# A change to a kernel

A Trainium2 kernel in raw Bass. Each change is traced through the code before it is run; then its result is given, and at the end why.

## The inputs

From the reference program:

~~~python
D_MODEL = 1024
BATCH = 1
SEQ = 1024
DEPTH = 2
D_CONV = 512
CONV_WIDTH = 31
N_HEADS = 8
D_HEAD_OUT = 64
D_ATTN = N_HEADS * D_HEAD_OUT
D_MIX = D_CONV + D_ATTN
Q_LORA = 256
KV_LORA = 128
N_IDX_HEADS = 8
D_IDX = 64
TOPK_MAX = 256
N_BUCKETS = 32
MAX_DISTANCE = 128
Q_BLOCK = 128
EPS = 1e-6
SPLIT_SIZES = (D_CONV, D_CONV, D_CONV, Q_LORA, KV_LORA, D_IDX, N_IDX_HEADS, D_ATTN)
D_IN_PROJ = sum(SPLIT_SIZES)
DEPTH_2 = 1
D_RG = D_MODEL
RG_BLOCK_W = 256
RG_BLOCKS = D_RG // RG_BLOCK_W
CONV_W = 4
RG_C = 8.0
HG_EXPAND = 128
HG_HEADS = D_MODEL // HG_EXPAND
HG_DK = HG_EXPAND
HG_DV = D_MODEL // HG_HEADS
HG_CHUNK = 32
F_MIN = 1e-30
D_FF = 4 * D_MODEL
NORM_EPS = 1e-6
SPLIT_SIZES_2 = (D_RG, D_RG, HG_HEADS * HG_DK, HG_HEADS * HG_DK, HG_HEADS * HG_DV, HG_HEADS * HG_DV, D_MODEL, D_MODEL)
D_IN = sum(SPLIT_SIZES_2)
SPLIT_POINTS = tuple(np.cumsum(SPLIT_SIZES_2)[:-1].tolist())
_drawn_inputs = setup_inputs
def setup_inputs(seed=0):
    out = dict(first_inputs(seed))
    for name, value in second_inputs(seed + 1).items():
        if name != "x":
            out[name + "_2"] = value
    return out
def setup_inputs(seed=0):
    import zlib
    import numpy as np
    out = dict(_drawn_inputs(seed))
    spreads = {}
    factors = {'conv_b': 2.841,
     'conv_ln_b': 3.891,
     'q_norm_g': 3.692,
     'norm_mix_2': 3.859,
     'b_r_2': 55.567,
     'b_i_2': 28.669,
     'hg_norm_2': 23.253,
     'norm_mlp_2': 12.406,
     'norm_final_2': 7.409,
     'conv_b_2': 5.228}
    for name, (base, spread) in spreads.items():
        noise = np.random.default_rng([zlib.crc32(name.encode()), seed]).standard_normal(out[name].shape)
        drawn = base * np.exp(spread * noise) if base else spread * noise
        out[name] = __import__('jax').numpy.asarray(drawn.astype(out[name].dtype))
    for name, factor in factors.items():
        out[name] = (out[name] * factor).astype(out[name].dtype)
    return out
~~~

## The kernel

This version passes the check below. Parts that the changes do not touch are left out, as marked.

~~~python
from contextlib import ExitStack
import concourse.bass as bass
import concourse.mybir as mybir
import numpy as np
F32, BF16, I32 = mybir.dt.float32, mybir.dt.bfloat16, mybir.dt.int32
ALU, ACT, AX = mybir.AluOpType, mybir.ActivationFunctionType, mybir.AxisListType
P = 128
T = 1024
NT = T // P
D = 1024
KT = D // P
LAYERS = 2
# ... lines 13 to 15 left out
EPS = 1e-6
NEG = -3.0e38
# ... lines 18 to 24 stand in the diff
CHUNKS += [(2, f"o{j}") for j in range(4)]
MLP = [("up", 0)] + [c for j in range(1, 16) for c in (("up", j), ("dn", j - 1))] + [("dn", 15)]
CHUNKS += [(2, f"{c}{j}") for c, j in MLP]
CHUNK_AT = {c: n for n, c in enumerate(CHUNKS)}
# ... lines 29 to 40 left out
    big = 16 + (np.log(nf / np.float32(16)) / np.float32(np.log(8.0)) * np.float32(16)).astype(np.int32)
# ... lines 42 to 57 left out
def build(nc, ap, events):
    ctx = ExitStack()
    with ctx:
# ... lines 61 to 63 left out
        s_act_setup = ctx.enter_context(nc.semaphore("act_setup"))
# ... lines 65 to 70 left out
        s_conv_act = ctx.enter_context(nc.semaphore("conv_act"))
        s_conv_dve = ctx.enter_context(nc.semaphore("conv_dve"))
        s_diag = ctx.enter_context(nc.semaphore("diag"))
        s_dve_setup = ctx.enter_context(nc.semaphore("dve_setup"))
        s_dve_step = ctx.enter_context(nc.semaphore("dve_step"))
        s_fin = ctx.enter_context(nc.semaphore("fin"))
        s_g_in = [ctx.enter_context(nc.semaphore(f"g_in{i}")) for i in range(2)]
        s_g_out = [ctx.enter_context(nc.semaphore(f"g_out{i}")) for i in range(4)]
        s_gemm = ctx.enter_context(nc.semaphore("gemm"))
        s_gp_in = ctx.enter_context(nc.semaphore("gp_in"))
        s_gr_in = [ctx.enter_context(nc.semaphore(f"gr_in{i}")) for i in range(2)]
        s_hf = ctx.enter_context(nc.semaphore("hf"))
        s_hgrn = ctx.enter_context(nc.semaphore("hgrn"))
        s_hgrn_act = ctx.enter_context(nc.semaphore("hgrn_act"))
        s_hgrn_dve = ctx.enter_context(nc.semaphore("hgrn_dve"))
        s_hot_in = ctx.enter_context(nc.semaphore("hot_in"))
        s_ht_hi = ctx.enter_context(nc.semaphore("ht_hi"))
        s_ht_lo = ctx.enter_context(nc.semaphore("ht_lo"))
        s_latent_act = ctx.enter_context(nc.semaphore("latent_act"))
        s_latent_dve = ctx.enter_context(nc.semaphore("latent_dve"))
        s_lmax = ctx.enter_context(nc.semaphore("lmax"))
# ... lines 92 to 94 left out
        s_ot_lo = ctx.enter_context(nc.semaphore("ot_lo"))
# ... lines 96 to 98 left out
        s_pt_lo = ctx.enter_context(nc.semaphore("pt_lo"))
        s_qt_hi = ctx.enter_context(nc.semaphore("qt_hi"))
        s_qt_lo = ctx.enter_context(nc.semaphore("qt_lo"))
        s_r2 = ctx.enter_context(nc.semaphore("r2"))
        s_read_act = ctx.enter_context(nc.semaphore("read_act"))
        s_relb_in = ctx.enter_context(nc.semaphore("relb_in"))
        s_relu = ctx.enter_context(nc.semaphore("relu"))
# ... lines 106 to 110 left out
        s_sq = ctx.enter_context(nc.semaphore("sq"))
        s_rb_out = ctx.enter_context(nc.semaphore("rb_out"))
        s_toep_in = ctx.enter_context(nc.semaphore("toep_in"))
        s_turn = ctx.enter_context(nc.semaphore("turn"))
# ... lines 115 to 117 left out
        s_w_split = ctx.enter_context(nc.semaphore("w_split"))
        s_weigh = ctx.enter_context(nc.semaphore("weigh"))
        s_x_in = [ctx.enter_context(nc.semaphore(f"x_in{i}")) for i in range(8)]
        s_x_old = [ctx.enter_context(nc.semaphore(f"x_old{i}")) for i in range(2)]
        s_x_out = [ctx.enter_context(nc.semaphore(f"x_out{i}")) for i in range(2)]
        s_x_sum = ctx.enter_context(nc.semaphore("x_sum"))
# ... lines 124 to 134 stand in the diff
        def mark(sem, *what, by=1):
            counts[sem.name] = counts.get(sem.name, 0) + by
            assert (sem.name, *what) not in seen, (sem.name, what)
            seen[(sem.name, *what)] = counts[sem.name]
            return by
        def also(sem, *what):
            seen[(sem.name, *what)] = counts[sem.name]
        def when(sem, *what):
            return events[(sem.name, *what)] if events else 1
# ... lines 144 to 156 left out
        ht_hi = sb("ht_hi", [P, KT, T], BF16)
        ht_lo = sb("ht_lo", [P, KT, T], BF16)
        AR = (nc.sbuf_usable_end - nc.sbuf_base) // 4 - 32
        arena = sb("arena", [P, AR])
# ... lines 161 to 168 left out
        def bf(at, n):
            return fl(at, n // 2).bitcast(BF16)
        def psum(name, shape):
            return ctx.enter_context(nc.psum_tensor(name, shape, F32))
        big = [psum("big0", [P, 1024]), psum("big1", [P, 1024])]
# ... lines 174 to 179 left out
        def take(pe, pool, *what):
            n = turns.get(pool, 0) % len(pools[pool])
            turns[pool] = turns.get(pool, 0) + 1
            before = last_use.get((pool, n))
            if before and events:
                sem, value = events[("read", *before)]
                pe.wait_ge(sems[sem], value)
            last_use[(pool, n)] = what
            slot[what] = n
            return pools[pool][n]
        def freed(sem, *what):
            seen[("read", *what)] = (sem.name, counts[sem.name])
        def tile(pool, *what):
            return pools[pool][slot[what]]
        def mm3(pe, out, a, b, start, stop):
            (ah, al), (bh, bl) = a, b
            pe.matmul(out, ah, bh, start=start, stop=False)
            pe.matmul(out, ah, bl, start=False, stop=False)
            return pe.matmul(out, al, bh, start=False, stop=stop)
        def chunk(l, name, kt):
            n = CHUNK_AT[(l, name)] % RING
            return [w[:, n, :].rearrange("p (k c) -> p k c", k=kt) for w in (w_hi, w_lo)]
        def v_(name, i, n=1):
            return vec[:, VEC[name] + i:VEC[name] + i + n]
        hT = (ht_hi, ht_lo)
        AP_ = ap
        DIAG = [diag[:, 0, :], diag[:, 1, :]]
        TP = T + TAPS - 1
        X_TOK = fl(0, 8192).rearrange("p (t d) -> p t d", t=NT)
        A_CONV = fl(0, 4 * TP).rearrange("p (c t) -> p c t", c=4)
        ACC = fl(4 * TP, 4096).rearrange("p (c t) -> p c t", c=4)
        at = 4 * TP + 4096
# ... lines 212 to 225 left out
        PB = [fl(at, 1024), fl(at + 1024, 1024)]
# ... lines 227 to 231 left out
        RBC = fl(at, 1024)
        at += 1024
        HF = [fl(at, 512), fl(at + 512, 512)]
        at += 1024
        OT = [[bf(at, 128), bf(at + 64, 128)], [bf(at + 128, 128), bf(at + 192, 128)]]
# ... lines 237 to 246 stand in the diff
        GB = [fl(at - 256 - 1024 - 1024 - 2048 - 4224 - 4096 + 1024 * i, 1024) for i in range(4)]
        cb = RBC.rearrange("p (k m) -> p k m", k=KT)
        GPR = HFW
        GLD = [HFW, RBC]
        def mask_of(tb):
            return causal[:, P:2 * P] if tb == 0 else causal[:, :] if tb == 1 else score[tb]
        def s_(at, n=1):
            return small[:, at:at + n]
# ... lines 255 to 261 stand in the diff
        at = 8192 + 2054
        XC = [fl(at + 1024 * c, 1024) for c in range(2)]
        XS = [bf(at + 2048, 2048).rearrange("p (k t) -> p k t", k=2), bf(at + 3072, 2048).rearrange("p (k t) -> p k t", k=2)]
# ... lines 265 to 285 left out
        FINISH = (10, 11)
        hsteps = [(c, st) for c in range(2) for st in ["diag"] + list(range(7)) + ["tr", "ds", "o", "ss"]]
# ... lines 288 to 294 stand in the diff
        @block.sync
        def _(sp):
# ... lines 297 to 310 left out
            for i in range(NT):
# ... lines 312 to 319 left out
                if i == 4:
                    sp.wait_ge(s_rb_out, when(s_rb_out))
                    sp.dma_start(TOEP, bass.AP(AP_["rb"].tensor, 0, [[1, P], [384, NH], [1, 2 * P]])).then_inc(s_toep_in, mark(s_toep_in, by=16))
            for n in range(RING):
                weights(n)
            for l in range(LAYERS):
# ... lines 326 to 334 stand in the diff
                            sp.wait_ge(s_conv_dve, when(s_conv_dve, "yc_lo", 0, 3))
                            sp.dma_start(GPR, AP_["g_post"][0:1, :].partition_broadcast(P)).then_inc(s_gp_in, mark(s_gp_in, 0, by=16))
                        ada(i)
                    sp.wait_ge(s_dve_setup, when(s_dve_setup, "gate_row", 0))
                    sp.dma_start(GPR, AP_["g_post"][1:2, :].partition_broadcast(P)).then_inc(s_gp_in, mark(s_gp_in, 1, by=16))
# ... lines 340 to 382 left out
        def _(pe):
            def gemm_f(l, name, ct, key, rhs=hT, kts=KT, cols=None, pool="big", cw=256, N=T):
                w = chunk(l, name, CH // cw)
                g = take(pe, pool, *key)
                c0 = ct * P if cols is None else cols[0]
                m = P if cols is None else cols[1] - cols[0]
                for half in range(N // 512):
                    for k in range(kts):
                        ins = mm3(pe, g[0:m, half * 512:(half + 1) * 512], [x[:, k, c0:c0 + m] for x in w],
                                  [x[:, k, half * 512:(half + 1) * 512] for x in rhs], k == 0, k == kts - 1)
                ins.then_inc(s_gemm, mark(s_gemm, *key))
            def chunk_used(l, name, sem):
                seen[("used", CHUNK_AT[(l, name)])] = (sem.name, counts[sem.name])
# ... lines 396 to 417 left out
            def transpose_x(l):
                for half in range(2):
                    for j in range(4):
                        pe.wait_ge(s_xn, when(s_xn, l, half * 4 + j))
                    for kp in range(4):
                        g = take(pe, "big", "hx", l, half, kp)
                        for kk in range(2):
                            for j in range(4):
                                k = 2 * kp + kk
# ... lines 427 to 432 stand in the diff
                    for j, s in enumerate(srcs):
                        ins = pe.matmul(g[:, half * 512:(half + 1) * 512], ones, s[:, half * 512:(half + 1) * 512],
                                        start=j == 0, stop=j == len(srcs) - 1)
                ins.then_inc(s_gemm, mark(s_gemm, *key))
            def out_proj(l, yT):
                for c in range(4):
                    pe.wait_ge(s_w_split, when(s_w_split, CHUNK_AT[(l, f"o{c}")]))
                    w = chunk(l, f"o{c}", KT)
                    for tp in range(4):
                        g = take(pe, "big", "y", l, c, tp)
                        for j in range(2):
                            t0 = (2 * tp + j) * P
                            for k in range(KT):
                                ins = mm3(pe, g[:, j * 512:j * 512 + 256], [x[:, k, t0:t0 + P] for x in yT],
                                          [x[:, k, :] for x in w], k == 0, k == KT - 1)
                        ins.then_inc(s_gemm, mark(s_gemm, "y", l, c, tp))
                    chunk_used(l, f"o{c}", s_gemm)
# ... lines 450 to 456 left out
            for l in range(LAYERS):
# ... lines 458 to 464 left out
                pe.wait_ge(s_w_split, when(s_w_split, CHUNK_AT[(l, "cq")]))
                gemm_f(l, "cq", 0, ("cq", l, 0))
                gemm_f(l, "cq", 1, ("cq", l, 1))
                chunk_used(l, "cq", s_gemm)
                pe.wait_ge(s_w_split, when(s_w_split, CHUNK_AT[(l, "kvk")]))
# ... lines 470 to 482 stand in the diff
                ones_sum(("kvs", l), [HFW])
                pe.wait_ge(s_w_split, when(s_w_split, CHUNK_AT[(l, "qi")]))
                w = chunk(l, "qi", 1)
                g = take(pe, "t", "wi", l)
# ... lines 487 to 512 left out
                for tb in range(2, NT):
                    N = (tb + 1) * P
                    for h in range(NH):
                        g = take(pe, "big", "s", l, tb, h)
                        r0 = (h % 2) * 64
                        for c0 in range(0, N, 512):
                            c1 = min(N, c0 + 512)
# ... lines 520 to 525 stand in the diff
                    gemm_f(l, "pw2", n, ("pw2", l, n), rhs=LN_T, kts=4, cw=512)
                chunk_used(l, "pw2", s_gemm)
                if l == 0:
                    pe.wait_ge(s_dve_setup, when(s_dve_setup, "cb"))
# ... lines 530 to 535 stand in the diff
                pe.wait_ge(s_latent_dve, when(s_latent_dve, "kvtok_lo", l))
                steps = [(tb, h) for tb in range(NT) for h in range(NH)]
                def queries(tb):
                    g = take(pe, "big", "qt", l, tb)
# ... lines 540 to 544 left out
                def logits(tb, h):
                    N = (tb + 1) * P
# ... lines 547 to 580 left out
                for i in range(n + 5):
# ... lines 582 to 590 left out
                        values(*steps[i - 5], g)
                    if 1 <= i <= n:
# ... lines 593 to 601 stand in the diff
                for c in ("xa", "f", "q"):
                    pe.wait_ge(s_w_split, when(s_w_split, CHUNK_AT[(2, f"{c}{b}")]))
                    gemm_f(2, f"{c}{b}", 0, (c, b, 0))
                    gemm_f(2, f"{c}{b}", 1, (c, b, 1))
# ... lines 606 to 608 left out
                for tp in range(4):
                    g = take(pe, "big", "v", b, tp)
                    for j in range(2):
                        t0 = (2 * tp + j) * P
# ... lines 613 to 617 left out
                def hgrn(c, st):
                    key = (b, c, st)
                    v = VT[:, :, c * P:(c + 1) * P]
                    if st == "diag":
                        pe.wait_ge(s_read_act, when(s_read_act, "q", b, c))
                        pe.wait_ge(s_hgrn_dve, when(s_hgrn_dve, "kf0", b, c))
                        for half in range(2):
                            g = take(pe, "t", "hs", *key, half)
                            for s in range(4):
                                t0 = (half * 4 + s) * P
                                ins = pe.matmul(g[:, s * P:(s + 1) * P], KF[c][:, t0:t0 + P], QE[c][:, t0:t0 + P], start=True, stop=True)
                            ins.then_inc(s_hgrn, mark(s_hgrn, *key, half))
                    elif st == "tr":
                        pe.wait_ge(s_hgrn_dve, when(s_hgrn_dve, "lvl", b, c, 6))
                        for half in range(2):
                            g = take(pe, "t", "hs", *key, half)
                            for s in range(4):
                                t0 = (half * 4 + s) * P
# ... lines 636 to 711 left out
        def _(act):
            def tok_norm(l, i, src, col_ssq, col_rstd, name):
                act.activation(HFW, src, ACT.Square, accum_out=s_(col_ssq + i)).then_inc(s_sq, mark(s_sq, name, l, i))
                act.wait_ge(s_sq, when(s_sq, name, l, i))
                act.activation(s_(col_rstd + i), s_(col_ssq + i), ACT.Sqrt, scale=1.0 / D, bias=s_(S_EPS)).then_inc(s_rms, mark(s_rms, name, l, i))
# ... lines 717 to 729 left out
            for l in range(LAYERS):
# ... lines 731 to 742 left out
                    act.activation(A_CONV[:, ct, TAPS - 1:TP], tile("big", "uv", l, ct)[:, :], ACT.Copy).then_inc(s_read_act, mark(s_read_act, "uv", l, ct))
                    freed(s_read_act, "uv", l, ct)
                    act.wait_ge(s_gemm, when(s_gemm, "ug", l, ct))
                    act.activation(ACC[:, ct, :], tile("big", "ug", l, ct)[:, :], ACT.Sigmoid).then_inc(s_read_act, mark(s_read_act, "ug", l, ct))
# ... lines 747 to 751 left out
                    g = tile("big", "cq", l, k)
# ... lines 753 to 758 left out
                act.activation(RAW, tile("big", "kv", l)[:, :], ACT.Copy).then_inc(s_latent_act, mark(s_latent_act, "kv_raw", l))
                act.activation(HFW, tile("big", "kv", l)[:, :], ACT.Square).then_inc(s_latent_act, mark(s_latent_act, "kv_sq", l))
                freed(s_latent_act, "kv", l)
                act.wait_ge(s_gemm, when(s_gemm, "ki", l))
                act.activation(RB, tile("big", "ki", l)[:, :], ACT.Copy).then_inc(s_latent_act, mark(s_latent_act, "ki_raw", l))
                act.activation(KID[0], tile("big", "ki", l)[:, :], ACT.Copy).then_inc(s_latent_act, mark(s_latent_act, "ki_hi", l))
                freed(s_latent_act, "ki", l)
                if l == 0:
                    act.wait_ge(s_ada_used, when(s_ada_used, 31))
# ... lines 768 to 781 stand in the diff
                freed(s_latent_act, "cqs", l)
                act.wait_ge(s_gemm, when(s_gemm, "kvs", l))
                act.activation(SQ[:, 0:T], tile("big", "kvs", l)[:, :], ACT.Sqrt, scale=1.0 / 128, bias=s_(S_EPS)).then_inc(s_latent_act, mark(s_latent_act, "kv_rms", l))
                freed(s_latent_act, "kvs", l)
                for k in range(2):
                    act.wait_ge(s_latent_dve, when(s_latent_dve, "cq_n", l, k))
                    act.activation(CQ[0][:, k, :], CQ_RAW[:, k, :], ACT.Copy).then_inc(s_latent_act, mark(s_latent_act, "cq_hi", l, k))
                act.wait_ge(s_latent_dve, when(s_latent_dve, "kv_n", l))
                act.activation(KVT[0], RAW, ACT.Copy).then_inc(s_latent_act, mark(s_latent_act, "kvt_hi", l))
                act.wait_ge(s_gemm, when(s_gemm, "kvtok", l))
                act.activation(KVK[0], tile("big", "kvtok", l)[:, :].rearrange("p (s c) -> p s c", s=NT), ACT.Copy).then_inc(s_latent_act, mark(s_latent_act, "kvtok_hi", l))
# ... lines 793 to 799 stand in the diff
                    act.activation(A_CONV_SQ[:, c, :], ACC[:, c, :], ACT.Square).then_inc(s_conv_act, mark(s_conv_act, "ln_sq", l, c))
                also(s_conv_act, "ln_sq", l)
                act.wait_ge(s_gemm, when(s_gemm, "var", l))
                act.activation(RBC, tile("big", "var", l)[:, :], ACT.Sqrt, scale=1.0 / DC, bias=s_(S_EPS)).then_inc(s_conv_act, mark(s_conv_act, "ln_rms", l))
# ... lines 804 to 812 left out
                for i, (tb, h) in enumerate(steps):
                    N = (tb + 1) * P
                    act.wait_ge(s_gemm, when(s_gemm, "s", l, tb, h))
                    if i >= 2:
# ... lines 817 to 826 stand in the diff
                    act.activation(ht_hi[:, n, :], GLD[n % 2], ACT.Copy).then_inc(s_conv_act, mark(s_conv_act, "yc_hi", l, n))
# ... lines 828 to 833 stand in the diff
                def queries(tb):
                    act.wait_ge(s_gemm, when(s_gemm, "qt", l, tb))
                    if tb >= 2:
                        act.wait_ge(s_gemm, when(s_gemm, "lg", l, tb - 2, NH - 1))
                    act.activation(QT[tb % 2][0], tile("big", "qt", l, tb)[:, :].rearrange("p (h t) -> p h t", h=NH), ACT.Copy,
                                   scale=float(P) ** (-0.5)).then_inc(s_qt_hi, mark(s_qt_hi, l, tb))
                queries(0)
                for i in range(n + 7):
                    if i < n and steps[i][1] == 0:
# ... lines 843 to 848 stand in the diff
                        for q0 in range(0, tb + 1, 4):
                            m = min(tb + 1, q0 + 4) - q0
                            act.wait_ge(s_turn, when(s_turn, "pt", l, tb, h, q0))
# ... lines 852 to 860 left out
                    if i < n:
                        tb, h = steps[i]
                        N = (tb + 1) * P
                        act.wait_ge(s_nmx, when(s_nmx, l, tb, h))
                        act.activation(PB[h % 2][:, 0:N], PB[h % 2][:, 0:N], ACT.Exp, bias=s_(S_NMX + h % 2), accum_out=s_(S_SUM + h % 2)).then_inc(s_prob, mark(s_prob, l, tb, h))
                        if h == 3 and tb < NT - 1:
                            queries(tb + 1)
                    if i >= 7 and steps[i - 7][1] % 2 == 1:
# ... lines 869 to 888 stand in the diff
                        act.wait_ge(s_hf, when(s_hf, l, half, k))
                        act.activation(ht_hi[:, k, half * 512:(half + 1) * 512], HF[k % 2], ACT.Copy).then_inc(s_ht_hi, mark(s_ht_hi, l, half, k))
            def evac(out, func, *key, **kw):
                act.wait_ge(s_gemm, when(s_gemm, *key))
                act.activation(out, tile("big", *key)[:, :], func, **kw).then_inc(s_read_act, mark(s_read_act, *key))
# ... lines 894 to 912 left out
                    g = tile("big", "f", b, c)
# ... lines 914 to 926 left out
                    act.activation(VT[:, 2 * tp:2 * tp + 2, :], tile("big", "v", b, tp)[:, :].rearrange("p (j c) -> p j c", j=2)[:, :, 0:256], ACT.Copy).then_inc(s_hgrn_act, mark(s_hgrn_act, "v_in", b, tp))
# ... lines 928 to 1017 left out
        def _(dve):
            steps_ = [0]
            def step(ins):
                steps_[0] += 1
                ins.then_inc(s_dve_step, 1)
                dve.wait_ge(s_dve_step, steps_[0])
# ... lines 1024 to 1030 left out
                step(dve.tensor_reduce(s_(S_T, 16), tile("big", "ada", l)[:, 0:128].rearrange("p (n k) -> p n k", k=8), AX.X, ALU.add))
# ... lines 1032 to 1040 left out
                step(dve.tensor_tensor(gate_row[:, l, :], gate_row[:, l, :], tile("big", "gate", l)[:, :], ALU.add))
# ... lines 1042 to 1053 left out
                        g = tile("big", "hx", l, half, kp)
# ... lines 1055 to 1071 left out
            for l in range(LAYERS):
# ... lines 1073 to 1106 left out
                freed(s_latent_dve, "wi", l)
                dve.wait_ge(s_latent_act, when(s_latent_act, "kvtok_hi", l))
                dve.tensor_tensor(KVK[1], tile("big", "kvtok", l)[:, :].rearrange("p (s c) -> p s c", s=NT), KVK[0], ALU.subtract).then_inc(s_latent_dve, mark(s_latent_dve, "kvtok_lo", l))
                freed(s_latent_dve, "kvtok", l)
# ... lines 1111 to 1117 stand in the diff
                for c in range(4):
                    dve.scalar_tensor_tensor(ACC[:, c, :], tile("big", "mean", l)[:, :], -1.0 / DC, ACC[:, c, :], ALU.mult, ALU.add).then_inc(s_conv_dve, mark(s_conv_dve, "ln_c", l, c))
                freed(s_conv_dve, "mean", l)
                dve.wait_ge(s_conv_act, when(s_conv_act, "ln_rms", l))
# ... lines 1122 to 1125 left out
                    dve.tensor_tensor(ACC[:, c, :], ACC[:, c, :], RBC, ALU.mult).then_inc(s_conv_dve, mark(s_conv_dve, "ln_z", l, c))
# ... lines 1127 to 1132 left out
                for i, (tb, h) in enumerate(steps):
                    N = (tb + 1) * P
                    w = s_(S_W + tb * 8 + h)
                    dve.wait_ge(s_relu, when(s_relu, l, i))
                    if h == 0:
# ... lines 1138 to 1140 left out
                        dve.tensor_scalar(score[tb], PB[i % 2][:, 0:N], w, None, ALU.mult).then_inc(s_acc, mark(s_acc, l, i))
                        dve.wait_ge(s_acc, when(s_acc, l, i))
                        step(dve.tensor_tensor(score[tb][:, N - P:N], score[tb][:, N - P:N], causal[:, P:2 * P], ALU.add))
                    else:
# ... lines 1145 to 1183 stand in the diff
                    count(lambda j: fbits[:, j:j + 1].bitcast(F32))
                    step(dve.tensor_scalar(hit, cnt, TOPK - 0.5, None, ALU.is_ge))
# ... lines 1186 to 1189 left out
                for j, tb in enumerate(TBS):
                    N = (tb + 1) * P
                    thr = fbits[:, j:j + 1].bitcast(F32)
                    eq, run = PB[0][:, 0:N], PB[1][:, 0:N]
                    step(dve.tensor_scalar(eq, score[tb], thr, None, ALU.is_equal))
                    step(dve.tensor_tensor_scan(run, eq, eq, 0.0, ALU.add, ALU.max))
                    step(dve.scalar_tensor_tensor(eq, run, s_(S_KEEP + j), eq, ALU.is_le, ALU.mult))
                    step(dve.scalar_tensor_tensor(eq, score[tb], thr, eq, ALU.is_gt, ALU.add))
                    step(dve.tensor_scalar(score[tb], eq, -1.0, -NEG, ALU.add, ALU.mult))
                steps = [(tb, h) for tb in range(NT) for h in range(NH)]
                n = len(steps)
                def queries(tb):
                    dve.wait_ge(s_qt_hi, when(s_qt_hi, l, tb))
                    dve.scalar_tensor_tensor(QT[tb % 2][1], tile("big", "qt", l, tb)[:, :].rearrange("p (h t) -> p h t", h=NH), float(P) ** (-0.5),
                                             QT[tb % 2][0], ALU.mult, ALU.subtract).then_inc(s_qt_lo, mark(s_qt_lo, l, tb))
                    freed(s_qt_lo, "qt", l, tb)
                queries(0)
                for i in range(n + 8):
# ... lines 1208 to 1212 left out
                    if i < n:
                        tb, h = steps[i]
                        N = (tb + 1) * P
# ... lines 1216 to 1218 left out
                        dve.tensor_tensor_reduce(PB[h % 2][:, 0:N], tile("big", "lg", l, tb, h)[:, 0:N], mask_of(tb), 1.0, NEG, ALU.add, ALU.max,
                                                 s_(S_NMX + h % 2)).then_inc(s_lmax, mark(s_lmax, l, tb, h))
# ... lines 1221 to 1238 left out
                    if 6 <= i < n + 6:
# ... lines 1240 to 1243 left out
                        if i >= 10 and h % 2 == 0:
                            before = steps[i - 10]
                            dve.wait_ge(s_ya_lo, when(s_ya_lo, l, before[0], before[1] // 2))
                        dve.tensor_tensor(YF[r0:r0 + 64, h // 2 % 2, :], tile("o", "o", l, i - 1)[r0:r0 + 64, P:2 * P], GR[tb % 2][r0:r0 + 64, h // 2, :], ALU.mult).then_inc(s_ya, mark(s_ya, l, tb, h))
                        freed(s_ya, "o", l, i - 1)
                    if 8 <= i and steps[i - 8][1] % 2 == 1:
# ... lines 1250 to 1261 stand in the diff
            dve.tensor_tensor(LB, v_("lb", 0, 8), v_("lb", 0, 8), ALU.subtract).then_inc(s_dve_setup, mark(s_dve_setup, "lb_d"))
            dve.wait_ge(s_act_setup, when(s_act_setup, "lam_exp"))
            step(dve.tensor_scalar(Z2, E_, 2.0, None, ALU.add))
# ... lines 1265 to 1413 left out
                    dve.tensor_tensor(x, x, tile("big", "y", 2, c, tp)[:, :].rearrange("p (j c) -> p j c", j=2)[:, :, 0:256], ALU.add).then_inc(s_x_y, mark(s_x_y, c, tp))
# ... lines 1415 to 1434 left out
                        dve.tensor_tensor(XR[:, t, :], XR[:, t, :], tile("big", "dn", j, t)[:, :], ALU.add).then_inc(s_x_sum, mark(s_x_sum, j, t))
# ... lines 1436 to 1445 left out
def pack(inputs):
    f = {k: np.asarray(v) for k, v in inputs.items()}
    w = np.zeros((len(CHUNKS), P, CH), np.float32)
    def put(l, name, *parts):
        at = 0
        for a in parts:
            a = a.reshape(-1, P, a.shape[-1]).transpose(1, 0, 2)
            k = a.shape[1]
            w[CHUNK_AT[(l, name)]].reshape(P, k, -1)[:, :, at:at + a.shape[2]] = a
            at += a.shape[2]
    for l in range(LAYERS):
        wi = f["w_in"][l]
# ... lines 1458 to 1464 stand in the diff
        q[:, 0:1024] = f["w_qidx"][l].reshape(2, P, 512).transpose(1, 0, 2).reshape(P, 1024)
        q[:, 1024:1088] = wi[:, 1984:1992].reshape(KT, P, 8).transpose(1, 0, 2).reshape(P, 64)
        put(l, "uq", f["w_uq"][l])
        w[CHUNK_AT[(l, "uv")]][:, 0:512] = f["w_uv"][l].transpose(1, 0, 2).reshape(P, 512)
# ... lines 1469 to 1485 left out
def pack_2(f, put, w):
    wi = f["w_in_2"][0]
    at = {c: i * D for i, c in enumerate(["xa", "ga", "q", "f", "v", "gg", "ma", "mb"])}
# ... lines 1489 to 1497 left out
def kernel(**inputs):
# ... lines 1499 to 1502 left out
    for _ in range(2):
# ... lines 1504 to 1508 left out
        ap["gs"] = nc.dram_tensor("gs", (8, P, T), F32, kind="Internal").ap()
# ... lines 1510 to 1512 left out
~~~

## The check

Each version is built for the chip and then run in the instruction-level simulator with its race detector on. The run must end, and the outputs must be finite and agree with the reference within bounds. A version can fail by a data race, a semaphore race, a deadlock, NaN or inf, wrong values, a read of memory that it has not written, or a refusal by the build. The simulator fills memory that was never written with NaN and refuses most reads of bytes that still belong to an earlier tile.

## Change 1, to the kernel above

~~~diff
--- before.py
+++ after.py
@@ -18,7 +18,8 @@
 CH = 2048
 RING = 3
 DC = 512
-L_CHUNKS = ["u0", "u1", "u2", "u3", "cq", "kvk", "g0", "g1", "g2", "g3", "qi", "uq", "uv", "pw2", "o0", "o1", "o2", "o3"]
+L_CHUNKS = ["u0", "u1", "u2", "u3", "cq", "kvk", "g0", "g1", "qi", "g2", "g3", "pw2", "oc0", "oc1",
+            "uq", "uv", "oa0", "oa1"]
 B_CHUNKS = ["xa", "f", "q", "v", "ri", "ga", "ma", "gg", "mb"]
 CHUNKS = [(l, c) for l in range(LAYERS) for c in L_CHUNKS]
 CHUNKS += [(2, f"{c}{b}") for b in range(4) for c in B_CHUNKS]
@@ -124,11 +125,12 @@
         s_x_y = ctx.enter_context(nc.semaphore("x_y"))
         s_xn = ctx.enter_context(nc.semaphore("xn"))
         s_xnew = ctx.enter_context(nc.semaphore("xnew"))
+        s_y_half = ctx.enter_context(nc.semaphore("y_half"))
         s_y_tok = ctx.enter_context(nc.semaphore("y_tok"))
         s_ya = ctx.enter_context(nc.semaphore("ya"))
         s_ya_hi = ctx.enter_context(nc.semaphore("ya_hi"))
         s_ya_lo = ctx.enter_context(nc.semaphore("ya_lo"))
-        readers = (s_act_setup, s_conv_act, s_conv_dve, s_dve_setup, s_dve_step, s_gemm, s_hf, s_hgrn_act, s_hgrn_dve, s_latent_act, s_latent_dve, s_lmax, s_ot_lo, s_pt_lo, s_qt_lo, s_read_act, s_relu, s_weigh, s_x_sum, s_x_y, s_y_tok, s_ya)
+        readers = (s_act_setup, s_conv_act, s_conv_dve, s_dve_setup, s_dve_step, s_gemm, s_hf, s_hgrn_act, s_hgrn_dve, s_latent_act, s_latent_dve, s_lmax, s_ot_lo, s_pt_lo, s_qt_lo, s_read_act, s_relu, s_weigh, s_x_sum, s_x_y, s_y_half, s_y_tok, s_ya)
         sems = {s.name: s for s in readers}
         counts = {}
         seen = {}
@@ -237,10 +239,14 @@
         at += 256
         B1_END = at
         assert B1_END <= tail
+        TBS = range(2, NT)
         sc_at = [0, 0]
         for tb in range(2, NT):
             sc_at.append(sc_at[-1] + (0 if tb == 2 else tb * P))
         score = [None, None] + [SC[:, sc_at[tb]:sc_at[tb] + (tb + 1) * P] for tb in range(2, NT)]
+        is_over = [None, None, bf(at - 256, 3 * P)]
+        for tb in range(3, NT):
+            is_over.append(bf(at - 256 - 1024 - 1024 - 2048 + (sc_at[tb] - 3 * P) // 2, (tb + 1) * P))
         HFW = fl(at - 256 - 1024, 1024)
         A_CONV_SQ = fl(0, 4096).rearrange("p (c t) -> p c t", c=4)
         LN_T = [bf(4 * TP, 4096).rearrange("p (c t) -> p c t", c=4), bf(4 * TP + 2048, 4096).rearrange("p (c t) -> p c t", c=4)]
@@ -255,7 +261,6 @@
         S_SSQ, S_RSTD, S_SSQ2, S_RSTD2, S_GS, S_W, S_NMX, S_SUM, S_RIN = 0, 8, 16, 24, 32, 96, 160, 162, 164
         S_CNT, S_KEEP, S_T, S_C, S_EPS = 168, 176, 184, 240, 248
         GSL = [s_(S_GS + 16 * i, 16) for i in range(4)]
-        TBS = range(2, NT)
         Y2 = [bf(0, 8192).rearrange("p (k t) -> p k t", k=KT), bf(4096, 8192).rearrange("p (k t) -> p k t", k=KT)]
         XAP = fl(8192, 2054).rearrange("p (c t) -> p c t", c=2)
         R_ = [fl(8192, 1024), fl(8192 + 1027, 1024)]
@@ -288,7 +293,6 @@
         ADA_PIECES = [(0, n, k) for n in range(4) for k in range(KT)] + [(0, n, k) for n in (4, 5) for k in range(KT)]
         ADA_PIECES += [(1, n, k) for n in range(6) for k in range(KT)]
         ADA_AT = {p: i for i, p in enumerate(ADA_PIECES)}
-        JUNK2 = [PB[0], PB[1]]
         def x_out(sp, l, i):
             sp.wait_ge(s_xnew, when(s_xnew, l, i))
             sp.dma_start(AP_["xs"][l][i * P:(i + 1) * P, :], PB[i % 2]).then_inc(s_x_out[i % 2], mark(s_x_out[i % 2], l, i, by=16))
@@ -326,9 +330,9 @@
                 sp.dma_start(gate_row[:, l, :], AP_["b_gate"][l:l + 1, :].partition_broadcast(P)).then_inc(s_b_gate_in, mark(s_b_gate_in, l, by=16))
             for n in range(RING, len(CHUNKS)):
                 weights(n)
-                if n == CHUNK_AT[(0, "o2")]:
-                    for ct in range(8):
-                        sp.wait_ge(s_g_out[ct % 4], when(s_g_out[ct % 4], 0, ct))
+                if n == CHUNK_AT[(0, "uq")]:
+                    for ct in range(4):
+                        sp.wait_ge(s_g_out[ct], when(s_g_out[ct], 0, ct))
                     sp.wait_ge(s_gemm, when(s_gemm, "s", 0, NT - 1, NH - 1))
                     for i in range(32, 96):
                         if i == 40:
@@ -427,6 +431,24 @@
                                 ins = pe.transpose(g[:, kk * 512 + j * P:kk * 512 + (j + 1) * P],
                                                    X_TOK[:, half * 4 + j, k * P:(k + 1) * P], ident)
                         ins.then_inc(s_gemm, mark(s_gemm, "hx", l, half, kp))
+            def gates(l, c):
+                pe.wait_ge(s_w_split, when(s_w_split, CHUNK_AT[(l, f"g{c}")]))
+                gemm_f(l, f"g{c}", 0, ("g", l, 2 * c))
+                gemm_f(l, f"g{c}", 1, ("g", l, 2 * c + 1))
+                chunk_used(l, f"g{c}", s_gemm)
+            def out_half(l, part, yT):
+                for c in range(2):
+                    pe.wait_ge(s_w_split, when(s_w_split, CHUNK_AT[(l, f"o{part}{c}")]))
+                    w = chunk(l, f"o{part}{c}", 4)
+                    for tp in range(4):
+                        g = take(pe, "big", "y" + part, l, c, tp)
+                        for j in range(2):
+                            t0 = (2 * tp + j) * P
+                            for k in range(4):
+                                ins = mm3(pe, g[:, j * 512:(j + 1) * 512], [x[:, k, t0:t0 + P] for x in yT],
+                                          [x[:, k, :] for x in w], k == 0, k == 3)
+                        ins.then_inc(s_gemm, mark(s_gemm, "y" + part, l, c, tp))
+                    chunk_used(l, f"o{part}{c}", s_gemm)
             def ones_sum(key, srcs):
                 g = take(pe, "big", *key)
                 for half in range(2):
@@ -470,13 +492,8 @@
                 gemm_f(l, "kvk", 0, ("kv", l))
                 gemm_f(l, "kvk", 1, ("ki", l))
                 chunk_used(l, "kvk", s_gemm)
-                for c in range(4):
-                    pe.wait_ge(s_w_split, when(s_w_split, CHUNK_AT[(l, f"g{c}")]))
-                    gemm_f(l, f"g{c}", 0, ("g", l, 2 * c))
-                    gemm_f(l, f"g{c}", 1, ("g", l, 2 * c + 1))
-                    if c < 3:
-                        chunk_used(l, f"g{c}", s_gemm)
-                chunk_used(l, "g3", s_gemm)
+                gates(l, 0)
+                gates(l, 1)
                 pe.wait_ge(s_latent_act, when(s_latent_act, "cq_sq", l))
                 ones_sum(("cqs", l), [SQ[:, 0:1024], SQ[:, 1024:2048]])
                 pe.wait_ge(s_latent_act, when(s_latent_act, "kv_sq", l))
@@ -520,6 +537,8 @@
                             ins = mm3(pe, g[:, c0:c1], [x[r0:r0 + 64, h // 2, tb * P:(tb + 1) * P] for x in QI],
                                       [x[r0:r0 + 64, c0:c1] for x in KID], True, True)
                         ins.then_inc(s_gemm, mark(s_gemm, "s", l, tb, h))
+                gates(l, 2)
+                gates(l, 3)
                 pe.wait_ge(s_w_split, when(s_w_split, CHUNK_AT[(l, "pw2")]))
                 pe.wait_ge(s_conv_dve, when(s_conv_dve, "ln_lo", l, 3))
                 for n in range(4):
@@ -530,6 +549,8 @@
                     ada_gate(0)
                     ada_cols(1)
                     ada_gate(1)
+                pe.wait_ge(s_conv_dve, when(s_conv_dve, "yc_lo", l, 3))
+                out_half(l, "c", [x[:, 0:4, :] for x in hT])
                 pe.wait_ge(s_w_split, when(s_w_split, CHUNK_AT[(l, "uq")]))
                 pe.wait_ge(s_w_split, when(s_w_split, CHUNK_AT[(l, "uv")]))
                 uq, uv = chunk(l, "uq", 2), chunk(l, "uv", 1)
@@ -593,9 +614,8 @@
                         turn(*steps[i - 1])
                 chunk_used(l, "uq", s_gemm)
                 chunk_used(l, "uv", s_weigh)
-                pe.wait_ge(s_conv_dve, when(s_conv_dve, "yc_lo", l, 3))
                 pe.wait_ge(s_ya_lo, when(s_ya_lo, l, NT - 1, 3))
-                out_proj(l, hT)
+                out_half(l, "a", [x[:, 4:8, :] for x in hT])
             transpose_x(2)
             pe.wait_ge(s_ht_lo, when(s_ht_lo, "all", 2))
             for b in range(4):
@@ -768,14 +788,12 @@
                 else:
                     act.wait_ge(s_weigh, when(s_weigh, "uv", l - 1, NT - 1, NH - 1))
                     act.wait_ge(s_xn, when(s_xn, l, NT - 1))
-                for ct in range(8):
+                for ct in range(4):
                     act.wait_ge(s_gemm, when(s_gemm, "g", l, ct))
-                    if ct >= 4:
-                        act.wait_ge(s_g_out[(ct - 4) % 4], when(s_g_out[(ct - 4) % 4], l, ct - 4))
-                    act.activation(GB[ct % 4], tile("big", "g", l, ct)[:, :], ACT.Silu).then_inc(s_read_act, mark(s_read_act, "g", l, ct))
+                    act.activation(GB[ct], tile("big", "g", l, ct)[:, :], ACT.Silu).then_inc(s_read_act, mark(s_read_act, "g", l, ct))
                     freed(s_read_act, "g", l, ct)
                     act.wait_ge(s_read_act, when(s_read_act, "g", l, ct))
-                    act.dma_start(AP_["gs"][ct], GB[ct % 4]).then_inc(s_g_out[ct % 4], mark(s_g_out[ct % 4], l, ct, by=16))
+                    act.dma_start(AP_["gs"][ct], GB[ct]).then_inc(s_g_out[ct], mark(s_g_out[ct], l, ct, by=16))
                 act.wait_ge(s_gemm, when(s_gemm, "cqs", l))
                 act.wait_ge(s_latent_dve, when(s_latent_dve, "ki_lo", l))
                 act.activation(RB, tile("big", "cqs", l)[:, :], ACT.Sqrt, scale=1.0 / 256, bias=s_(S_EPS)).then_inc(s_latent_act, mark(s_latent_act, "cq_rms", l))
@@ -793,7 +811,7 @@
                 for n in range(4):
                     act.wait_ge(s_gemm, when(s_gemm, "qi", l, n))
                     for j in range(4):
-                        act.wait_ge(s_g_out[(4 + j) % 4], when(s_g_out[(4 + j) % 4], l, 4 + j))
+                        act.wait_ge(s_g_out[j], when(s_g_out[j], l, j))
                     act.activation(QI[0][:, n, :], tile("big", "qi", l, n)[:, :], ACT.Copy).then_inc(s_latent_act, mark(s_latent_act, "qi_hi", l, n))
                 for c in range(4):
                     act.wait_ge(s_conv_dve, when(s_conv_dve, "ln_c", l, c))
@@ -817,10 +835,19 @@
                         act.wait_ge(s_acc, when(s_acc, l, i - 2))
                     act.activation(PB[i % 2][:, 0:N], tile("big", "s", l, tb, h)[:, 0:N], ACT.Relu).then_inc(s_relu, mark(s_relu, l, i))
                     freed(s_relu, "s", l, tb, h)
+                act.wait_ge(s_conv_dve, when(s_conv_dve, "ln_z", l, 3))
+                act.wait_ge(s_latent_dve, when(s_latent_dve, "kvtok_lo", l))
+                act.wait_ge(s_gemm, when(s_gemm, "kvs", l))
+                for ct in range(4, 8):
+                    act.wait_ge(s_gemm, when(s_gemm, "g", l, ct))
+                    if ct >= 6:
+                        act.wait_ge(s_g_out[ct - 6], when(s_g_out[ct - 6], l, ct - 2))
+                    act.activation(GLD[ct % 2], tile("big", "g", l, ct)[:, :], ACT.Silu).then_inc(s_read_act, mark(s_read_act, "g", l, ct))
+                    freed(s_read_act, "g", l, ct)
+                    act.wait_ge(s_read_act, when(s_read_act, "g", l, ct))
+                    act.dma_start(AP_["gs"][ct], GLD[ct % 2]).then_inc(s_g_out[ct % 4], mark(s_g_out[ct % 4], l, ct, by=16))
                 for n in range(2):
-                    act.wait_ge(s_conv_dve, when(s_conv_dve, "ln_z", l, 3))
-                    act.wait_ge(s_latent_dve, when(s_latent_dve, "kvtok_lo", l))
-                    act.wait_ge(s_gemm, when(s_gemm, "kvs", l))
+                    act.wait_ge(s_g_out[n + 2], when(s_g_out[n + 2], l, n + 6))
                     act.dma_start(GLD[n], AP_["gs"][n]).then_inc(s_g_in[n], mark(s_g_in[n], l, n, by=16))
                 for n in range(4):
                     act.wait_ge(s_conv_dve, when(s_conv_dve, "yc", l, n))
@@ -828,6 +855,12 @@
                     if n < 2:
                         act.wait_ge(s_conv_dve, when(s_conv_dve, "yc_lo", l, n))
                         act.dma_start(GLD[n % 2], AP_["gs"][n + 2]).then_inc(s_g_in[n % 2], mark(s_g_in[n % 2], l, n + 2, by=16))
+                for c in range(2):
+                    for tp in range(4):
+                        act.wait_ge(s_gemm, when(s_gemm, "yc", l, c, tp))
+                        act.activation(X_TOK[:, 2 * tp:2 * tp + 2, c * 512:(c + 1) * 512], tile("big", "yc", l, c, tp)[:, :].rearrange("p (j c) -> p j c", j=2),
+                                       ACT.Copy).then_inc(s_y_half, mark(s_y_half, l, c, tp))
+                        freed(s_y_half, "yc", l, c, tp)
                 steps = [(tb, h) for tb in range(NT) for h in range(NH)]
                 n = len(steps)
                 act.wait_ge(s_conv_dve, when(s_conv_dve, "yc_lo", l, 3))
@@ -843,6 +876,9 @@
                         tb = steps[i][0]
                         if tb >= 2:
                             act.wait_ge(s_ya, when(s_ya, l, tb - 2, NH - 1))
+                        else:
+                            for ct in range(4):
+                                act.wait_ge(s_g_out[ct], when(s_g_out[ct], l, ct + 4))
                         act.dma_start(GR[tb % 2], AP_["gs"][4:8, :, tb * P:(tb + 1) * P].rearrange("c p t -> p c t")).then_inc(s_gr_in[tb % 2], mark(s_gr_in[tb % 2], l, tb, by=16))
                     if 2 <= i < n + 2:
                         tb, h = steps[i - 2]
@@ -869,20 +905,13 @@
                         tb, h = steps[i - 7]
                         act.wait_ge(s_ya, when(s_ya, l, tb, h))
                         act.activation(ht_hi[:, 4 + h // 2, tb * P:(tb + 1) * P], YF[:, h // 2 % 2, :], ACT.Copy).then_inc(s_ya_hi, mark(s_ya_hi, l, tb, h // 2))
-                for c in range(4):
-                    for tp in range(4):
-                        act.wait_ge(s_gemm, when(s_gemm, "y", l, c, tp))
-                        act.activation(X_TOK[:, 2 * tp:2 * tp + 2, c * 256:(c + 1) * 256], tile("big", "y", l, c, tp)[:, :].rearrange("p (j c) -> p j c", j=2)[:, :, 0:256], ACT.Copy).then_inc(s_y_tok, mark(s_y_tok, l, c, tp))
-                        freed(s_y_tok, "y", l, c, tp)
-                        if c == 3:
-                            for i in (2 * tp, 2 * tp + 1):
-                                act.wait_ge(s_y_tok, when(s_y_tok, l, c, tp))
-                                act.wait_ge(s_ya_lo, when(s_ya_lo, l, NT - 1, 3))
-                                if i:
-                                    act.wait_ge(s_sq, when(s_sq, "x", l + 1, i - 1))
-                                tok_norm(l, i, X_TOK[:, i, :], S_SSQ, S_RSTD, "y")
-                                act.wait_ge(s_xnew, when(s_xnew, l, i))
-                                tok_norm(l + 1, i, PB[i % 2], S_SSQ2, S_RSTD2, "x")
+                for i in range(NT):
+                    act.wait_ge(s_y_tok, when(s_y_tok, l, 1, i // 2))
+                    if i:
+                        act.wait_ge(s_sq, when(s_sq, "x", l + 1, i - 1))
+                    tok_norm(l, i, X_TOK[:, i, :], S_SSQ, S_RSTD, "y")
+                    act.wait_ge(s_xnew, when(s_xnew, l, i))
+                    tok_norm(l + 1, i, PB[i % 2], S_SSQ2, S_RSTD2, "x")
             def ht_part(l):
                 for half in range(2):
                     for k in range(KT):
@@ -1111,7 +1140,7 @@
                 for n in range(4):
                     dve.wait_ge(s_latent_act, when(s_latent_act, "qi_hi", l, n))
                     for j in range(4):
-                        dve.wait_ge(s_g_out[(4 + j) % 4], when(s_g_out[(4 + j) % 4], l, 4 + j))
+                        dve.wait_ge(s_g_out[j], when(s_g_out[j], l, j))
                     dve.tensor_tensor(QI[1][:, n, :], tile("big", "qi", l, n)[:, :], QI[0][:, n, :], ALU.subtract).then_inc(s_latent_dve, mark(s_latent_dve, "qi_lo", l, n))
                     freed(s_latent_dve, "qi", l, n)
                 dve.wait_ge(s_gemm, when(s_gemm, "mean", l))
@@ -1145,39 +1174,39 @@
                         dve.wait_ge(s_acc, when(s_acc, l, i - 1))
                         dve.scalar_tensor_tensor(score[tb], PB[i % 2][:, 0:N], w, score[tb], ALU.mult, ALU.add).then_inc(s_acc, mark(s_acc, l, i))
                 dve.wait_ge(s_acc, when(s_acc, l, len(steps) - 1))
-                for n in range(4):
-                    dve.wait_ge(s_gemm, when(s_gemm, "pw2", l, n))
-                    dve.wait_ge(s_g_in[n % 2], when(s_g_in[n % 2], l, n))
-                    dve.wait_ge(s_turn, when(s_turn, "wi", l))
-                    dve.tensor_tensor(GLD[n % 2], tile("big", "pw2", l, n)[:, :], GLD[n % 2], ALU.mult).then_inc(s_conv_dve, mark(s_conv_dve, "yc", l, n))
-                    freed(s_conv_dve, "pw2", l, n)
-                    dve.wait_ge(s_conv_act, when(s_conv_act, "yc_hi", l, n))
-                    dve.tensor_tensor(ht_lo[:, n, :], GLD[n % 2], ht_hi[:, n, :], ALU.subtract).then_inc(s_conv_dve, mark(s_conv_dve, "yc_lo", l, n))
-                dve.wait_ge(s_conv_dve, when(s_conv_dve, "yc_lo", l, 3))
-                if l == 0:
-                    dve.tensor_copy(cb, s_(S_C, 8).unsqueeze(2).broadcast_to((P, 8, P))).then_inc(s_dve_setup, mark(s_dve_setup, "cb"))
                 nb = len(TBS)
                 u, cand, flip, fbits, hit = [smalli[:, 8 * i:8 * i + nb] for i in range(5)]
                 cnt = s_(S_CNT, nb)
-                junk = PB[0]
                 def count(thr, op=ALU.is_ge):
                     for j, tb in enumerate(TBS):
                         N = (tb + 1) * P
-                        ins = dve.tensor_scalar(JUNK2[j % 2][:, 0:N], score[tb], thr(j), 0.0, op, ALU.add, accum_out=cnt[:, j:j + 1])
-                        if j < nb - 1:
-                            step(ins)
+                        ins = dve.tensor_scalar(is_over[tb], score[tb], thr(j), 0.0, op, ALU.add, accum_out=cnt[:, j:j + 1])
                     step(ins)
+                def gated_convolution():
+                    for n in range(4):
+                        dve.wait_ge(s_gemm, when(s_gemm, "pw2", l, n))
+                        dve.wait_ge(s_g_in[n % 2], when(s_g_in[n % 2], l, n))
+                        dve.wait_ge(s_turn, when(s_turn, "wi", l))
+                        dve.tensor_tensor(GLD[n % 2], tile("big", "pw2", l, n)[:, :], GLD[n % 2], ALU.mult).then_inc(s_conv_dve, mark(s_conv_dve, "yc", l, n))
+                        freed(s_conv_dve, "pw2", l, n)
+                        dve.wait_ge(s_conv_act, when(s_conv_act, "yc_hi", l, n))
+                        dve.tensor_tensor(ht_lo[:, n, :], GLD[n % 2], ht_hi[:, n, :], ALU.subtract).then_inc(s_conv_dve, mark(s_conv_dve, "yc_lo", l, n))
+                    dve.wait_ge(s_conv_dve, when(s_conv_dve, "yc_lo", l, 3))
+                    if l == 0:
+                        dve.tensor_copy(cb, s_(S_C, 8).unsqueeze(2).broadcast_to((P, 8, P))).then_inc(s_dve_setup, mark(s_dve_setup, "cb"))
                 count(lambda j: 0.0)
                 step(dve.tensor_scalar(hit, cnt, TOPK - 0.5, None, ALU.is_ge))
                 step(dve.tensor_scalar(u, hit, 31, None, ALU.logical_shift_left))
                 step(dve.tensor_scalar(flip, u, 31, None, ALU.arith_shift_right))
                 step(dve.tensor_scalar(flip, flip, 0x7fffffff, -1, ALU.bitwise_and, ALU.bitwise_xor))
                 for bit in range(30, -1, -1):
-                    if l == 0 and bit == 26:
+                    if bit == 25:
+                        gated_convolution()
+                    if l == 0 and bit == 19:
                         gate(0)
-                    if l == 0 and bit == 20:
+                    if l == 0 and bit == 14:
                         ada(1)
-                    if l == 0 and bit == 15:
+                    if l == 0 and bit == 9:
                         gate(1)
                     step(dve.tensor_scalar(cand, u, 1 << bit, None, ALU.bitwise_or))
                     step(dve.tensor_tensor(fbits, cand, flip, ALU.bitwise_xor))
@@ -1250,12 +1279,24 @@
                         tb, h = steps[i - 8]
                         dve.wait_ge(s_ya_hi, when(s_ya_hi, l, tb, h // 2))
                         dve.tensor_tensor(ht_lo[:, 4 + h // 2, tb * P:(tb + 1) * P], YF[:, h // 2 % 2, :], ht_hi[:, 4 + h // 2, tb * P:(tb + 1) * P], ALU.subtract).then_inc(s_ya_lo, mark(s_ya_lo, l, tb, h // 2))
-                for i in range(NT):
+                def residual(i):
                     rstd("y", l, i, S_RSTD)
                     step(dve.scalar_tensor_tensor(X_TOK[:, i, :], X_TOK[:, i, :], s_(S_RSTD + i), gate_row[:, l, :], ALU.mult, ALU.mult))
                     dve.wait_ge(s_x_old[i % 2], when(s_x_old[i % 2], l, i))
                     dve.tensor_tensor(PB[i % 2], PB[i % 2], X_TOK[:, i, :], ALU.add).then_inc(s_xnew, mark(s_xnew, l, i))
                     normalise(l + 1, i, PB[i % 2])
+                for c in range(2):
+                    for tp in range(4):
+                        dve.wait_ge(s_gemm, when(s_gemm, "ya", l, c, tp))
+                        dve.wait_ge(s_y_half, when(s_y_half, l, c, tp))
+                        y = X_TOK[:, 2 * tp:2 * tp + 2, c * 512:(c + 1) * 512]
+                        dve.tensor_tensor(y, y, tile("big", "ya", l, c, tp)[:, :].rearrange("p (j c) -> p j c", j=2), ALU.add).then_inc(s_y_tok, mark(s_y_tok, l, c, tp))
+                        freed(s_y_tok, "ya", l, c, tp)
+                        if c == 1 and tp:
+                            residual(2 * tp - 2)
+                            residual(2 * tp - 1)
+                residual(6)
+                residual(7)
             dve.tensor_copy(GSL[2][:, 8:16], v_("norm_mix", 0, 8)).then_inc(s_dve_setup, mark(s_dve_setup, "gain", 2))
             dve.tensor_copy(GSL[3][:, 8:16], v_("norm_mlp", 0, 8)).then_inc(s_dve_setup, mark(s_dve_setup, "gain", 3))
             E_, Z_, Z2, PL = [SCOL[:, 32 + 8 * i:40 + 8 * i] for i in range(4)]
@@ -1458,7 +1499,9 @@
         for ct in range(4):
             put(l, f"u{ct}", wi[:, ct * P:(ct + 1) * P], wi[:, DC + ct * P:DC + (ct + 1) * P])
             put(l, f"g{ct}", wi[:, 1024 + ct * 256:1024 + (ct + 1) * 256] if ct < 2 else wi[:, 1992 + (ct - 2) * 256:1992 + (ct - 1) * 256])
-            put(l, f"o{ct}", f["w_out"][l][:, ct * 256:(ct + 1) * 256])
+        for c in range(2):
+            put(l, f"oc{c}", f["w_out"][l][0:DC, c * 512:(c + 1) * 512])
+            put(l, f"oa{c}", f["w_out"][l][DC:, c * 512:(c + 1) * 512])
         put(l, "cq", wi[:, 1536:1792])
         put(l, "kvk", wi[:, 1792:1920], wi[:, 1920:1984], wi[:, 1920:1984])
         q = w[CHUNK_AT[(l, "qi")]]
~~~

### Trace

1. The diff in order.
   - `L_CHUNKS` is reordered; `o0..o3` become `oc0, oc1, oa0, oa1`.
   - `s_y_half` is added and joins `readers`.
   - `is_over[2..7]` are bf16 views in the arena; `JUNK2` goes and `TBS` moves up.
   - SP runs its ada loads at chunk `uq` and waits `s_g_out` for four tiles.
   - PE gets `gates` and `out_half`; gates 2 and 3 follow the index scores, and `yc` products precede attention.
   - ACT writes gates 0-3 through `GB` and 4-7 through `GLD`, evacuates `yc` into `X_TOK`, and waits `s_g_out` before `GR`.
   - `count` loses its inner steps; the gated convolution moves inside the search at bit 25.
   - DVE adds `ya` onto `X_TOK` and interleaves `residual`.
   - `pack` fills the new chunks.

2. Chunks. `oc0` holds `w_out[0:512, 0:512]`, reshaped to 4 × 128 × 512, so 4 × 512 = 2048 = `CH`. `chunk(l, name, 4)` gives [P, 4, 512]. The yT slices are `x[:, 0:4, :]` for the convolution and 4:8 for attention, matching the rows of `w_out`. Each product fills 512 fp32 columns, one 2 KiB bank, which the Trainium skill's PSUM page gives as the limit of a matmul. Two j groups fill the 1024-column `big` tile, each with its own start. Closed.

3. Does the ring deadlock? Indices: qi 8, g2 9, g3 10, pw2 11, oc0 12, oc1 13, uq 14, uv 15, oa0 16, oa1 17. Slot predecessors are n-3: uq follows pw2, uv follows oc0, oa0 follows oc1. PE consumes in the same order, and `uq`/`uv` finish before `oa0` is needed. SP stops after uq for ada loads; PE needs oc0 and oc1 only, issued already. At i == 40 SP waits `yc_lo 0 3`, which depends on pw2 and gates, not on a later chunk. No cycle in the printed lines; the body of `weights` is left out.

4. The `big` pool has two slots. In layer 0, pw2 takes four turns, then gate 0, ada 1, gate 1, then `yc`. Gate 1 waits for gate 0's read at bit 19; the first `yc` waits for ada 1's read at bit 14, the second for gate 1's read at bit 9. Does DVE wait on `yc` before those bits? Between bits 25 and 0 it waits for pw2, `s_g_in`, `yc_hi` and the ada tiles only. ACT supplies `yc_hi` before its own waits for `yc` products. The chain advances.

5. Gate semaphores. Tiles 0-3 put 16 on `s_g_out[0..3]`. Can tile 4's DMA add to `s_g_out[0]` while tile 0's is in flight? The `qi_hi` loop waits `act.wait_ge(s_g_out[j], when(s_g_out[j], l, j))` for all j earlier on ACT, so all four counts are full first. Tile 6 waits tile 4 on `s_g_out[0]`, tile 7 waits tile 5 on `s_g_out[1]`. One DMA is in flight per semaphore, as the skill's DMA page advises.

6. `GLD = [HFW, RBC]`. Before tile 4 overwrites HFW, ACT waits `kvs`, the PE's read of HFW; before RBC it waits `ln_z 3`. Loads of gs[0] and gs[1] wait `s_g_out[2]`, tile 6, and `s_g_out[3]`, tile 7, the last stores out of each buffer. `GR` for tb 0 waits tiles 4 to 7 on all four semaphores; later loads follow on ACT. Each DRAM read has its writer's full count.

7. Do the late gates read an overwritten `hT`? `yc_hi` writes `ht_hi[:, n, :]` only after `yc`, and `yc` waits pw2, which PE issues after `gates(l, 3)`. The skill's TensorE page says matmuls complete in program order. `ht_lo` follows `yc_hi`. Ordered.

8. `is_over` addresses. Going back from `at`: OT 256, HF 1024, RBC 1024, then 2048. SC is 384 + 512 + 640 + 768 + 896 + 1024 = 4224 words, agreeing with the next term in `GB`, and the 2048 in front of RBC agrees with PB's size. Lines 227 to 231 are left out, so this identification is arithmetical. Tiles 3 to 7 need 3840/2 = 1920 words of 2048; tile 2 needs 192 of OT's 256. Offsets are 0, 256, 576, 960, 1408, so all are disjoint.

9. Does early attention hit them? After bit 25 PE can run on to `qt` for step 0. PB is next written by DVE's own `tensor_tensor_reduce`, after the search. OT holds attention outputs, which need probabilities and so DVE's row maxima, also later. QT gets written by ACT during the search, but it should not be the 2048 words if those are PB. The relu reads of PB finish at the `s_acc` wait before the first count.

10. `count` without steps: each of six instructions writes its own `is_over[tb]` and `cnt[:, j:j+1]`; none reads another's result. The last is stepped, and the skill's PSUM page calls the VectorE queue strict FIFO, so its completion covers its five predecessors. The bf16 output is only 0 or 1, and the accumulator goes to fp32 `cnt`, so counts up to 1024 remain exact.

11. `X_TOK` is words 0..8191, over A_CONV, ACC and LN_T. ACT writes it after the `yc` product, which follows pw2's reads of LN_T on PE and every LN instruction. Might an attention buffer lie there? The printed ones from PB on start at or above 8312; QT, GR and YF are defined in lines left out. Nothing printed puts them below 8192.

12. End of a layer. DVE adds `ya` after `s_y_half` and `s_gemm`, incrementing `s_y_tok`. ACT's norm i waits `s_y_tok, l, 1, i // 2`; `residual(i)` waits for ACT's rms, so its own read of the sum is ordered too. For c = 1, tp = 1, residuals 0 and 1 run, needing tile 0 only; tp = 3 runs 4 and 5, then 6 and 7 follow. ACT's `xnew` wait is answered each time. HFW is written after `ya`, which PE issues after the last `ya_lo`.

13. Weighing: no printed line fails. The riskiest access is `X_TOK` written before attention; `act.wait_ge(s_gemm, when(s_gemm, "yc", l, c, tp))` closes it for the visible owners. Residual risk is an unseen alias in the arena, which would be a race. The forecast is a pass.

Verdict before the run: it passes the check (chance of passing: 71 in 100).

### Result

The version passed the check.

## Why change 1 passed

A near version failed with a data race:

~~~text
RaceCondition: Single-core race (core 0)
WRITE(arena) without proper synchronization with prior op WRITE(arena) which is DVE instruction #297, but this WRITE is only synchronized with DVE instructions through #257.
[cut]
~~~

From that version to this one:

~~~diff
--- before.py
+++ after.py
@@ -127,5 +127,4 @@
         s_xnew = ctx.enter_context(nc.semaphore("xnew"))
         s_y_half = ctx.enter_context(nc.semaphore("y_half"))
-        s_chosen = ctx.enter_context(nc.semaphore("chosen"))
         s_y_tok = ctx.enter_context(nc.semaphore("y_tok"))
         s_ya = ctx.enter_context(nc.semaphore("ya"))
@@ -246,5 +245,7 @@
             sc_at.append(sc_at[-1] + (0 if tb == 2 else tb * P))
         score = [None, None] + [SC[:, sc_at[tb]:sc_at[tb] + (tb + 1) * P] for tb in range(2, NT)]
-        is_over = [None, None] + [bf(at - 256 - 1024 - 1024 - 2048 + sc_at[tb] // 2, (tb + 1) * P) for tb in TBS]
+        is_over = [None, None, bf(at - 256, 3 * P)]
+        for tb in range(3, NT):
+            is_over.append(bf(at - 256 - 1024 - 1024 - 2048 + (sc_at[tb] - 3 * P) // 2, (tb + 1) * P))
         HFW = fl(at - 256 - 1024, 1024)
         A_CONV_SQ = fl(0, 4096).rearrange("p (c t) -> p c t", c=4)
@@ -877,5 +878,4 @@
                             act.wait_ge(s_ya, when(s_ya, l, tb - 2, NH - 1))
                         else:
-                            act.wait_ge(s_chosen, when(s_chosen, l))
                             for ct in range(4):
                                 act.wait_ge(s_g_out[ct], when(s_g_out[ct], l, ct + 4))
@@ -1226,5 +1226,4 @@
                     step(dve.scalar_tensor_tensor(eq, score[tb], thr, eq, ALU.is_gt, ALU.add))
                     step(dve.tensor_scalar(score[tb], eq, -1.0, -NEG, ALU.add, ALU.mult))
-                dve.engine_nop().then_inc(s_chosen, mark(s_chosen, l))
                 steps = [(tb, h) for tb in range(NT) for h in range(NH)]
                 n = len(steps)
~~~

The fragile place is the home of the search's throwaway outputs. `count` writes `is_over[tb]` while ACT refills `GLD = [HFW, RBC]`, and no wait in or before ACT's new gate loop is for the search.

`RBC` starts at `at - 2304`. The near version placed each tile at `at - 256 - 1024 - 1024 - 2048 + sc_at[tb] // 2`. For tile 7, `sc_at` is 3200, so it starts at `at - 2752`. Its 1024 bf16 elements fill 512 words and end at `at - 2240`, which is 64 words inside `RBC`. Nothing made ACT's writes to `GLD[1]`, or its load of `gs[1]`, wait for those counts.

The message shows an arena WRITE unordered with the earlier WRITE of DVE #297. It does not name the later writer; likely it is ACT's Silu or the load into `GLD[1]`.

In this version `(sc_at[tb] - 3 * P) // 2` starts tile 7 at 1408, ending at 1920 of 2048 words. `bf(at - 256, 3 * P)` moves tile 2 to `OT`, 192 of 256 words. No throwaway output then shares bytes with `RBC` or `HFW`. The rule, that overlapping writes of two engines must be ordered, comes from the message; the overlap comes from the code.

The trace in hindsight. The forecast was right. Step 8 decided it: its offsets 0, 256, 576, 960, 1408 and its sums 4224 and 1920 recount correctly, and they keep the counts out of `RBC`.

Step 4 is false where DVE is said to wait "for pw2, s_g_in, yc_hi and the ada tiles only": `gated_convolution` also waits `s_turn` for "wi" and its own `yc_lo`. Step 9 is false where it has PB next written by `tensor_tensor_reduce`: DVE writes it before that in the tie loop, through `eq, run = PB[0][:, 0:N], PB[1][:, 0:N]`. The writer is still DVE and comes after the bit search, so the step's conclusion stands.

Step 8's reading of the 2048 words as PB, step 3's view of `weights` and step 11's view of QT, GR and YF rested on left-out lines. Step 10's covering of five predecessors was inferred from FIFO. The pass shows that none of these doubts fails in the simulator; a chip was not run.

To carry over. When scratch outputs are packed into a region next to a buffer that another engine refills, add the last tile's start and length against the region's end. If it overruns, look for a wait that orders the two writers.
